# A change to a kernel

A Trainium2 kernel in Tile. Each change is traced through the code before it is run; then its result is given, and at the end why.

## The inputs

From the reference program:

~~~python
D_MODEL = 1024
BATCH = 1
SEQ = 256
DEPTH = 2
CHUNK = 64
MEM_LEN = 256
Q_BLOCK = 128
RMS_EPS = 1e-6
NEG_INF = -1e30
FOX_HEAD_DIM = 64
FOX_HEADS = (D_MODEL // 2) // FOX_HEAD_DIM
DIFF_QK_DIM = 64
DIFF_V_DIM = 2 * DIFF_QK_DIM
DIFF_HEADS = (D_MODEL // 2) // DIFF_V_DIM
ATTN_IN_WIDTH = 3 * FOX_HEADS * FOX_HEAD_DIM + FOX_HEADS + DIFF_HEADS * (4 * DIFF_QK_DIM + DIFF_V_DIM)
MLSTM_HEADS = 4
MLSTM_V_DIM = D_MODEL // MLSTM_HEADS
MLSTM_QK_DIM = MLSTM_V_DIM // 2
MLSTM_CONV = 4
MLSTM_IN_WIDTH = 2 * MLSTM_HEADS * MLSTM_QK_DIM + 2 * MLSTM_HEADS * MLSTM_V_DIM + 2 * MLSTM_HEADS
XATTN_HEADS = 4
XATTN_HEAD_DIM = D_MODEL // XATTN_HEADS
D_FF = 256 * math.ceil(8 * D_MODEL / 3 / 256)
FFN_CONV = 3
N_EVEN = (DEPTH + 1) // 2
N_ODD = DEPTH // 2
GRID_W = 64
CTX_LEN = 256
ROPE_BASE = 10000.0
EPS = 1e-6
MLA_HEADS = 8
MLA_NOPE = 64
MLA_ROPE = 32
MLA_QK = MLA_NOPE + MLA_ROPE
MLA_V = 64
MLA_Q_RANK = 384
MLA_KV_RANK = 256
GQA_HEADS = 8
GQA_KV_HEADS = 2
def setup_inputs(seed=0):
    out = dict(first_inputs(seed))
    for name, value in second_inputs(seed + 1).items():
        if name != "x":
            out[name + "_2"] = value
    return out
def setup_inputs(seed=0):
    import zlib
    import numpy as np
    out = dict(_drawn_inputs(seed))
    spreads = {}
    factors = {'mix_norm': 2.738,
     'xattn_norm': 8.0,
     'mem_norm': 8.0,
     'ffn_norm': 3.289,
     'diff_lk1': 8.0,
     'diff_lq2': 8.0,
     'diff_subln': 5.982,
     'mlstm_b_i': 64.0,
     'mlstm_head_norm': 8.0,
     'ffn_conv_b': 3.367,
     'final_norm': 2.994,
     'ctx_2': 3.317,
     'b_mod_2': 4.074,
     'g_norm1_2': 8.0,
     'g_norm2_2': 6.572,
     'g_cq_2': 8.0,
     'g_ckv_2': 8.0,
     'g_qn_mla_2': 8.0,
     'g_kn_mla_2': 8.0,
     'g_qn_gqa_2': 8.0,
     'g_kn_gqa_2': 8.0,
     'conv_b_2': 8.0}
    for name, (base, spread) in spreads.items():
        noise = np.random.default_rng([zlib.crc32(name.encode()), seed]).standard_normal(out[name].shape)
        drawn = base * np.exp(spread * noise) if base else spread * noise
        out[name] = __import__('jax').numpy.asarray(drawn.astype(out[name].dtype))
    for name, factor in factors.items():
        out[name] = (out[name] * factor).astype(out[name].dtype)
    return out
~~~

## The kernel

This version passes the check below. Parts that the changes do not touch are left out, as marked.

~~~python
import math
from contextlib import ExitStack
import concourse.bass as bass
import concourse.tile as tile
from concourse import mybir
F32 = mybir.dt.float32
F32R = mybir.dt.float32r
AF = mybir.ActivationFunctionType
ALU = mybir.AluOpType
AX = mybir.AxisListType
PSUM = bass.MemoryType.PSUM
P = 128
D = 1024
T = 256
FF = 2816
NF = FF // P
NEG = -1e30
EPS = 1e-6
class Xt:
    def __init__(self, hi, lo):
        self.hi, self.lo = hi, lo
class Net:
    def __init__(self, ctx, tc, a, out, taps=None):
        self.tc, self.nc, self.a, self.out, self.taps = tc, tc.nc, a, out, taps
        self.res = self.pool(ctx, "res", 1)
        self.sp = self.pool(ctx, "small", 3)
        self.rawp = self.pool(ctx, "raw", 2)
        self.hlp = self.pool(ctx, "hl", 3)
    def pool(self, ctx, name, bufs, **k):
        return ctx.enter_context(self.tc.tile_pool(name=name, bufs=bufs, **k))
    def scope(self, ctx, i, slots, roles, banks):
        self.ap = self.pool(ctx, f"act{i}", slots)
        self.banks = {t: self.pool(ctx, f"{t}{i}", n, space=PSUM) for t, n in banks}
        self.cp = self.pool(ctx, f"const{i}", 1)
        self.wp = self.pool(ctx, f"work{i}", 3)
        self.roles = {n: (r[0], k) for r, k in roles for n in r}
    def tap(self, name, t):
        if self.taps is not None and name in self.taps:
            self.nc.sync.dma_start(out=self.taps[name], in_=t)
    def slot(self, shape, dt=F32, name="s"):
        return self.ap.tile(shape, dt, name=name, tag="s")
    def work(self, shape, name, dt=F32):
        tag, bufs = self.roles[name]
        return self.wp.tile(shape, dt, name=name, tag=tag, bufs=bufs)
    def small(self, n, name):
        return self.sp.tile([P, n], F32, name=name, tag=f"{name}{n}")
    def bank(self, shape, tag="mm"):
        return self.banks[tag].tile(shape, F32, name=tag, tag=tag)
    def load(self, name, shape, pool=None, src=None):
        t = (pool or self.cp).tile(shape, F32, name=name, tag=name)
        self.nc.sync.dma_start(out=t, in_=self.a[name] if src is None else src)
        return t
    def stream(self, name, run=0, short=0):
        return Stream(self, self.a[name], run, short)
    def split(self, src, hi, lo):
        self.nc.scalar.copy(out=hi, in_=src)
        self.nc.vector.tensor_sub(out=lo, in0=src, in1=hi.bitcast(F32))
    def mm3(self, ps, whi, wlo, xhi, xlo, first, last):
        m = self.nc.tensor.matmul
        m(ps, whi, xhi, start=first, stop=False)
        m(ps, whi, xlo, start=False, stop=False)
        m(ps, wlo, xhi, start=False, stop=last)
    def mm3t(self, ps, xhi, xlo, whi, wlo, first, last):
        m = self.nc.tensor.matmul
        m(ps, xhi, whi, start=first, stop=False)
        m(ps, xhi, wlo, start=False, stop=False)
        m(ps, xlo, whi, start=False, stop=last)
    def feat(self, ps, st, ft, x, kt=8):
        hi, lo = st.unit(ft * kt // 8)
        o = (ft * kt % 8) * P
        for k in range(kt):
            w = slice(o + k * P, o + k * P + P)
            self.mm3(ps, hi[:, w], lo[:, w], x[k].hi, x[k].lo, k == 0, k == kt - 1)
    def feat_pairs(self, st, n, x, emit, base=0):
        for j in range(n // 2):
            ps = self.bank([P, 2, T])
            for s in range(2):
                self.feat(ps[:, s], st, base + 2 * j + s, x)
            emit(j, ps)
    def tok(self, st, base, x, nt, emit, width=256, per=4, wide=False):
        b = 1 if wide else 2
        ps = [self.bank([P, b, width], "acc") for _ in range(nt // b)]
        for k, v in enumerate(x):
            hi, lo = st.unit(base + k // per)
            w = slice((k % per) * width, (k % per) * width + width)
            for t in range(nt):
                s = slice(t * P, t * P + P)
                self.mm3t(ps[t // b][:, t % b], v.hi[:, s], v.lo[:, s], hi[:, w], lo[:, w],
                           k == 0 and t % b == 0, k == len(x) - 1 and t % b == b - 1)
        for s in range(nt // b):
            emit(s, ps[s])
    def sumsq(self, x, ss, t, h):
        junk = self.work([P, 512], "junk", mybir.dt.bfloat16)
        self.nc.scalar.activation(out=junk, in_=x[:, t, 512 * h:512 * h + 512], func=AF.Square,
                                  accum_out=ss[:, 2 * t + h:2 * t + h + 1])
    def power(self, out, in_):
        n = in_.shape[-1]
        self.nc.gpsimd.tensor_tensor(out=out, in0=in_, in1=self.mhalf[:, :n], op=ALU.pow)
    def new_xt(self):
        r = []
        for k in range(8):
            t = self.slot([P, 2, T], F32R, "xt")
            r.append(Xt(t[:, 0], t[:, 1]))
        return r
    def rstd(self, ss):
        v = self.small(2, "nv")
        s2 = ss.rearrange("p (t h) -> p h t", h=2)
        self.nc.vector.scalar_tensor_tensor(out=v, in0=s2[:, 0], scalar=D * EPS, in1=s2[:, 1], op0=ALU.add, op1=ALU.add)
        r = self.small(2, "nr")
        self.power(r, v)
        return r
    def norm(self, x, ss, gain, shift=None, dst=None):
        nc = self.nc
        r = self.rstd(ss)
        dst = dst or self.new_xt()
        for h in range(2):
            xs = []
            for t in range(2):
                s = self.work([P, 512], "xs")
                nc.vector.tensor_scalar(out=s, in0=x[:, t, 512 * h:512 * h + 512], scalar1=r[:, t:t + 1], scalar2=None, op0=ALU.mult)
                xs.append(s)
            for j in range(2):
                ps = self.bank([P, 2, T])
                for i in range(2):
                    for t in range(2):
                        f = 2 * j + i
                        nc.tensor.transpose(ps[:, i, t * P:t * P + P], xs[t][:, f * P:f * P + P], self.ident)
                for i in range(2):
                    f = 4 * h + 2 * j + i
                    self.evac(ps[:, i], dst[f], gain[:, f:f + 1], None if shift is None else shift[:, f:f + 1])
        return dst
    def evac(self, ps, d, scale=None, shift=None):
        nc = self.nc
        if shift is not None:
            w = self.work([P, ps.shape[-1]], "ev")
            nc.vector.tensor_scalar(out=w, in0=ps, scalar1=scale, scalar2=shift, op0=ALU.mult, op1=ALU.add)
            nc.scalar.copy(out=d.hi, in_=w)
            nc.vector.tensor_sub(out=d.lo, in0=w, in1=d.hi.bitcast(F32))
        elif scale is not None:
            nc.scalar.activation(out=d.hi, in_=ps, func=AF.Identity, scale=scale)
            nc.vector.scalar_tensor_tensor(out=d.lo, in0=ps, scalar=scale, in1=d.hi.bitcast(F32), op0=ALU.mult, op1=ALU.subtract)
        else:
            nc.scalar.copy(out=d.hi, in_=ps)
            nc.vector.tensor_sub(out=d.lo, in0=ps, in1=d.hi.bitcast(F32))
    def setup(self):
        nc, a = self.nc, self.a
        self.x = self.res.tile([P, 2, D], F32, name="x")
        for t in range(2):
            nc.sync.dma_start(out=self.x[:, t], in_=a["x"][t])
        self.gains = self.load("gains", [P, 13, 8], self.res)
        self.ident = self.load("ident", [P, P], self.res)
        self.mhalf = self.res.tile([P, 16], F32, name="mhalf")
        nc.gpsimd.memset(self.mhalf, -0.5)
        nc.vector.tensor_scalar(out=self.gains, in0=self.gains, scalar1=32.0, scalar2=None, op0=ALU.mult)
        self.ss = self.sums(self.x)
        self.bd = self.load("b_rows", [P, 16])
        self.tri = self.load("tri", [P, 2, T])
        self.mcausal = self.load("mcausal", [P, 384])
        self.mchunk = self.load("mchunk", [P, 384])
    def sums(self, x, pool=None, name=None):
        ss = self.small(4, "ss") if pool is None else pool.tile([P, 4], F32, name=name)
        for t in range(2):
            for h in range(2):
                self.sumsq(x, ss, t, h)
        return ss
    def row(self, i, n=8, o=0):
        return self.ident[o:o + n, o + i:o + i + 1].to_broadcast([n, P])
    def add_res(self, x, ss):
        def emit(c):
            def f(s, ps):
                d = x[:, :, 256 * c:256 * c + 256]
                self.nc.vector.tensor_add(out=d, in0=ps, in1=d)
                if c % 2:
                    for t in range(2):
                        self.sumsq(x, ss, t, c // 2)
            return f
        return emit
    def add_part(self, x, c):
        def f(s, ps):
            d = x[:, :, 256 * c:256 * c + 256]
            self.nc.vector.tensor_add(out=d, in0=ps, in1=d)
        return f
# ... lines 183 to 203 left out
    def log_sigmoid(self, z, n):
        nc = self.nc
        e, lo = self.small(n, "lse"), self.small(n, "lsl")
        nc.scalar.activation(out=e, in_=z, func=AF.Abs)
        nc.scalar.activation(out=e, in_=e, func=AF.Exp, scale=-1.0)
        nc.scalar.activation(out=e, in_=e, func=AF.Ln, bias=1.0)
        nc.vector.scalar_tensor_tensor(out=lo, in0=z, scalar=0.0, in1=e, op0=ALU.min, op1=ALU.subtract)
        return lo
    def pre_tok(self, wname, xt):
        nc = self.nc
        raw = self.wp.tile([P, 64], F32, name="w8", tag="w8", bufs=1)
        nc.sync.dma_start(out=raw, in_=self.a[wname])
        hi = self.wp.tile([P, 64], F32R, name="w8h", tag="w8h", bufs=1)
        lo = self.wp.tile([P, 64], F32R, name="w8l", tag="w8l", bufs=1)
# ... lines 218 to 224 left out
    def mixer0(self, fill):
# ... lines 226 to 235 left out
        fneg = self.cp.tile([8, T], F32, name="fneg")
# ... lines 237 to 239 left out
        junk = self.work([P, 64], "lamj")
# ... lines 241 to 246 left out
        nlam = self.cp.tile([P, 1], F32, name="nlam")
# ... lines 248 to 252 left out
        def vout(c):
            def f(s, ps):
                v[c] = self.slot([P, 2, T], name="v")
                nc.vector.tensor_copy(out=v[c], in_=ps)
            return f
        qk = {}
        def qkout(j, ps):
            qk[j] = self.slot([P, 2, T], name="qk")
            nc.scalar.copy(out=qk[j], in_=ps)
# ... lines 262 to 289 left out
        for h in range(4):
# ... lines 291 to 301 left out
            for n, s in enumerate(parts):
                nc.vector.tensor_scalar(out=es[1][:, s], in0=es[1][:, s], scalar1=rr[:, 2 + n:3 + n], scalar2=None, op0=ALU.mult)
                nc.vector.scalar_tensor_tensor(out=es[0][:, s], in0=es[0][:, s], scalar=rr[:, n:n + 1], in1=es[1][:, s],
                                               op0=ALU.mult, op1=ALU.add)
            pt = self.pt3(es[0])
            ops = self.bank([P, 2, P], "ao")
            vh = v[2 + h // 2][:, :, P * (h % 2):P * (h % 2) + P]
            nc.tensor.matmul(ops[:, 0], pt[:, 0:128], vh[:, 0], start=True, stop=True)
            nc.tensor.matmul(ops[:, 1], pt[:, 128:256], vh[:, 0], start=True, stop=False)
            nc.tensor.matmul(ops[:, 1], pt[:, 256:384], vh[:, 1], start=False, stop=True)
            ss = self.small(2, "dss")
            junk = self.work([P, 2, P], "mh")
            for t in range(2):
                nc.scalar.activation(out=junk[:, t], in_=ops[:, t], func=AF.Square, accum_out=ss[:, t:t + 1])
            nc.vector.tensor_scalar(out=ss, in0=ss, scalar1=128 * EPS, scalar2=None, op0=ALU.add)
            rd = self.small(2, "drd")
            self.power(rd, ss)
            for t in range(2):
                nc.vector.tensor_scalar(out=junk[:, t], in0=ops[:, t], scalar1=rd[:, t:t + 1], scalar2=None, op0=ALU.mult)
            tp = self.bank([P, T], "tp")
            for t in range(2):
                nc.tensor.transpose(tp[:, t * P:t * P + P], junk[:, t], self.ident)
            t = self.slot([P, 2, T], F32R, "o")
            o[4 + h] = Xt(t[:, 0], t[:, 1])
            self.evac(tp, o[4 + h], gsub)
        fill()
        self.ss = self.small(4, "ss")
        self.project("w_out0", o)
    def project(self, wname, o):
        emit = self.add_res(self.x, self.ss)
        st = self.stream(wname)
        for c in range(4):
            self.tok(st, 2 * c, o, 2, emit(c))
    def mem_setup(self):
        self.mem = self.res.tile([P, 2, D], F32, name="mem", tag="second")
        for t in range(2):
            self.nc.sync.dma_start(out=self.mem[:, t], in_=self.a["mem"][t])
        self.mss = self.sums(self.mem, self.res, "mss")
    def mem_kv(self, l):
        nc = self.nc
        xt = self.norm(self.mem, self.mss, self.gains[:, 4 * l + 2])
        k, v = [], []
        def kout(j, ps):
            t = self.slot([P, 2, T], name="mk")
            nc.scalar.copy(out=t, in_=ps)
            k.append(t)
        def vout(t, ps):
            s = self.slot([P, 2, T], name="mv")
            nc.vector.tensor_copy(out=s, in_=ps)
            v.append(s)
        def keys():
            self.feat_pairs(self.stream(f"w_mk{l}"), 8, xt, kout)
        def values():
            st = self.stream(f"w_mv{l}")
            for c in range(4):
                self.tok(st, 2 * c, xt, 2, vout)
        return (k, v), keys, values
    def xattn(self, l, fill):
        nc = self.nc
        xt = self.norm(self.x, self.ss, self.gains[:, 4 * l + 1])
        km, v = self.mkv[l]
        q = {}
        def qout(j, ps):
            q[j] = self.slot([P, 2, T], name="xq")
            nc.scalar.copy(out=q[j], in_=ps)
        self.feat_pairs(self.stream(f"w_xq{l}"), 8, xt, qout)
        o = [None] * 8
        for h in range(4):
            pt = self.work([P, 2, T], "pt")
            for t in range(2):
                s = slice(t * P, t * P + P)
                ps = self.bank([P, T], "at")
                for i in range(2):
                    nc.tensor.matmul(ps, q[h][:, i, s], km[h][:, i], start=(i == 0), stop=(i == 1))
                e, sm = self.softmax(ps, None, 0.0625, [slice(0, T)], "e")
                rs = self.small(1, "rs")
# ... lines 378 to 380 left out
                for i in range(2):
                    nc.tensor.transpose(tp[:, i], e[:, i * P:i * P + P], self.ident)
                nc.scalar.copy(out=pt[:, :, s], in_=tp)
            for i in range(2):
                ops = self.bank([P, T], "ao")
                for n in range(2):
                    nc.tensor.matmul(ops, v[h][:, n, i * P:i * P + P], pt[:, n], start=(n == 0), stop=(n == 1))
                t = self.slot([P, 2, T], F32R, "o")
                o[2 * h + i] = Xt(t[:, 0], t[:, 1])
                self.evac(ops, o[2 * h + i])
        fill()
        self.ss = self.small(4, "ss")
        self.project(f"w_xo{l}", o)
    def ffn1(self, l, side=None):
        nc = self.nc
        xt = self.norm(self.x, self.ss, self.gains[:, 4 * l + 3])
        self.ss = self.small(4, "ss")
        emit = self.add_res(self.x, self.ss)
        cw = self.wp.tile([P, 44, 4], F32, name="cw", tag="cw", bufs=1)
        nc.sync.dma_start(out=cw, in_=self.a[f"conv{l}"])
        up, down = self.stream(f"w_up{l}"), self.stream(f"w_dn{l}", 3, 768)
        for js in (range(0, 11), range(11, 22)):
            hs = []
            for j in js:
                if side and j % 2 == 0 and j < 16:
                    side()
                ps = self.bank([P, 2, T])
                ys = []
                for s in range(2):
                    self.feat(ps[:, s], up, 2 * j + s, xt)
                for s in range(2):
                    w = cw[:, 2 * j + s]
                    y = self.work([P, T], "y")
                    nc.scalar.activation(out=y, in_=ps[:, s], func=AF.Identity, scale=w[:, 2:3], bias=w[:, 3:4])
                    for k in (1, 2):
                        nc.vector.scalar_tensor_tensor(out=y[:, k:], in0=ps[:, s, :T - k], scalar=w[:, 2 - k:3 - k], in1=y[:, k:],
                                                       op0=ALU.mult, op1=ALU.add)
                    ys.append(y)
                g = self.work([P, T], "gg")
                nc.scalar.activation(out=g, in_=ys[0], func=AF.Gelu_apprx_tanh)
                h = self.work([P, T], "h")
                nc.vector.tensor_mul(out=h, in0=g, in1=ys[1])
                t = self.slot([P, 2, T], F32R, "hb")
                hs.append(Xt(t[:, 0], t[:, 1]))
                self.split(h, t[:, 0], t[:, 1])
            for c in range(4):
                self.tok(down, 6 * c + js[0] // 11 * 3, hs, 2, emit(c) if js[-1] == 21 else self.add_part(self.x, c))
    def mixer1(self, fill):
# ... lines 429 to 440 left out
        bt = self.cp.tile([P, 2, 4], F32, name="bt")
        ct = self.cp.tile([P, 2, 4], F32, name="ct")
# ... lines 443 to 447 left out
        crow = self.cp.tile([4, T], F32, name="crow")
# ... lines 449 to 465 left out
        def vout(t, ps):
            s = self.slot([P, 2, T], name="v")
            nc.vector.tensor_copy(out=s, in_=ps)
            v.append(s)
        def gout(t, ps):
            s = self.slot([P, 2, T], name="og")
            nc.scalar.activation(out=s, in_=ps, func=AF.Tanh, scale=0.5)
            nc.vector.tensor_scalar(out=s, in0=s, scalar1=1.0, scalar2=None, op0=ALU.add)
            og.append(s)
# ... lines 475 to 480 left out
        for h in range(4):
# ... lines 482 to 506 left out
            nc.vector.reciprocal(out=dn, in_=dn)
            pt = self.pt3(w)
            ops = self.bank([P, 2, T], "ao")
            nc.tensor.matmul(ops[:, 0], pt[:, 0:128], v[h][:, 0], start=True, stop=True)
            nc.tensor.matmul(ops[:, 1], pt[:, 128:256], v[h][:, 0], start=True, stop=False)
            nc.tensor.matmul(ops[:, 1], pt[:, 256:384], v[h][:, 1], start=False, stop=True)
            hh = self.work([P, 2, T], "mh")
            ss, rd = self.small(2, "mss"), self.small(2, "mrd")
            junk = self.work([P, T], "mj")
            for t in range(2):
                nc.vector.tensor_scalar(out=hh[:, t], in0=ops[:, t], scalar1=dn[:, t:t + 1], scalar2=None, op0=ALU.mult)
                nc.scalar.activation(out=junk, in_=hh[:, t], func=AF.Square, accum_out=ss[:, t:t + 1])
            nc.vector.tensor_scalar(out=ss, in0=ss, scalar1=T * EPS, scalar2=None, op0=ALU.add)
            self.power(rd, ss)
# ... lines 521 to 524 left out
            for i in range(2):
                for t in range(2):
                    nc.tensor.transpose(tp[:, i, t * P:t * P + P], hh[:, t, i * P:i * P + P], self.ident)
            for i in range(2):
                f = 2 * h + i
                t = self.slot([P, 2, T], F32R, "o")
                o[f] = Xt(t[:, 0], t[:, 1])
                self.evac(tp[:, i], o[f], gn[:, f:f + 1])
        fill()
        self.ss = self.small(4, "ss")
        self.project("w_out1", o)
    def modulation(self, l):
        nc = self.nc
        if l == 0:
            cc = self.load("cvec", [P, 8, 2], self.res)
            th = self.small(16, "cth")
            th3 = th.rearrange("p (k s) -> p k s", s=2)
            nc.scalar.activation(out=th3, in_=cc, func=AF.Tanh, scale=0.5)
            nc.vector.scalar_tensor_tensor(out=th3, in0=th3, scalar=1.0, in1=cc, op0=ALU.add, op1=ALU.mult)
            self.cs = self.res.tile([P, 8, 32], F32, name="cs")
            nc.gpsimd.memset(self.cs, 0.0)
            nc.vector.tensor_scalar(out=self.cs[:, :, :2], in0=th3, scalar1=0.5, scalar2=None, op0=ALU.mult)
        gates = self.res.tile([P, 512], F32, name="gates", tag=f"gates{l}")
        cols = {part: self.res.tile([P, 2, 8], F32, name="mc", tag=f"mc{l}{part}") for part in (0, 1, 3, 4)}
        def step():
            c3, k = f.n // 8, f.n % 8
            if f.n == 24:
                return
            f.n += 1
            if k == 0:
                f.row = self.work([P, 512], "mr")
                nc.sync.dma_start(out=f.row, in_=self.a[f"b_mod{l}"][c3])
                f.ps = self.bank([P, 512], "ao")
            raw = self.rawp.tile([P, 4, 512], F32, name="raw", tag="raw")
            nc.sync.dma_start(out=raw, in_=self.a[f"w_mod{l}"][c3, k])
            for j in range(4):
                nc.tensor.matmul(f.ps[32 * j:32 * j + 32], self.cs[:, k], raw[:, j], start=(k == 0), stop=(k == 7),
                                 tile_position=(0, 32 * j))
            if k < 7:
                return
            for h in range(2):
                s = slice(64 * h, 64 * h + 64)
                part = 2 * c3 + h
                r = f.row if part in cols else gates
                nc.vector.tensor_add(out=r[s], in0=f.ps[s], in1=f.row[s])
                if part not in cols:
                    continue
                for g in range(2):
                    q = slice(64 * h + 32 * g, 64 * h + 32 * g + 32)
                    tp = self.bank([P, 4, 32], "tp")
                    for n in range(4):
                        nc.tensor.transpose(tp[:, n], f.row[q, n * P:n * P + P], self.ident[q, q])
                    nc.vector.tensor_copy(out=cols[part][:, :, 4 * g:4 * g + 4], in_=tp[:, :, 0:2].rearrange("p f s -> p s f"))
            if c3 == 2:
                for i, part in enumerate((1, 4)):
                    g = self.gains[:, 9 + 2 * l + i].unsqueeze(1).to_broadcast([P, 2, 8])
                    nc.vector.scalar_tensor_tensor(out=cols[part], in0=cols[part], scalar=1.0, in1=g, op0=ALU.add, op1=ALU.mult)
        def f(n=1):
            for _ in range(n):
                step()
        f.n, f.result = 0, (cols, gates)
        return f
    def gate_rows(self, gates, i, streams):
        g = {}
        for s in streams:
            for h in range(2):
                o = 64 * i + 32 * h
                ps = self.bank([P, 512])
                self.nc.tensor.matmul(ps, self.row(s, 32, o), gates[o:o + 32], start=True, stop=True)
                g[s, h] = self.work([P, 512], "gt")
                self.nc.scalar.copy(out=g[s, h], in_=ps)
        return g
    def setup2(self):
        nc = self.nc
        self.xc = self.res.tile([P, 2, D], F32, name="xc", tag="second")
        for t in range(2):
            nc.sync.dma_start(out=self.xc[:, t], in_=self.a["ctx"][t])
        self.ssc = self.sums(self.xc)
        self.rope = self.load("rope", [P, 2, 2, 96])
        self.one = self.cp.tile([P, 1], F32, name="one")
        nc.gpsimd.memset(self.one, 1.0)
    def rope_table(self, g, o, n, name):
        nc = self.nc
        t = self.cp.tile([P, 2, 2, n], F32, name=name, tag=name)
        w = n // 2
        r = self.rope[:, :, :, 0:32] if n == 32 else self.rope[:, :, :, 32:96]
        bc = lambda v: v.unsqueeze(1).to_broadcast([P, 2, v.shape[-1]])
        g = g[:, o:o + n]
        nc.vector.tensor_tensor(out=t[:, 0], in0=r[:, 0], in1=bc(g), op=ALU.mult)
        nc.vector.tensor_tensor(out=t[:, 1, :, :w], in0=r[:, 1, :, :w], in1=bc(g[:, w:]), op=ALU.mult)
        nc.vector.tensor_tensor(out=t[:, 1, :, w:], in0=r[:, 1, :, w:], in1=bc(g[:, :w]), op=ALU.mult)
        return t
    def rotate(self, v, tab):
        nc = self.nc
        _, q, m, n = v.shape
        w = n // 2
        a, b = self.work([P, q, m, n], "ra"), self.work([P, q, m, n], "rb")
        bc = lambda u: u.unsqueeze(2).to_broadcast([P, q, m, u.shape[-1]])
        nc.gpsimd.tensor_tensor(out=a, in0=v, in1=bc(tab[:, 0]), op=ALU.mult)
        nc.vector.tensor_tensor(out=b[:, :, :, :w], in0=v[:, :, :, w:], in1=bc(tab[:, 1, :, :w]), op=ALU.mult)
        nc.vector.tensor_tensor(out=b[:, :, :, w:], in0=v[:, :, :, :w], in1=bc(tab[:, 1, :, w:]), op=ALU.mult)
        nc.vector.tensor_tensor(out=v, in0=a, in1=b, op=ALU.add)
# ... lines 627 to 629 left out
        sq = self.work([P, q, m, n], "sq")
# ... lines 631 to 642 left out
    def wide(self, w=512):
        if w == T:
            t = self.slot([P, 2, T], F32R, "hl")
            return Xt(t[:, 0], t[:, 1])
        return Xt(self.slot([P, 512], F32R, "wh"), self.slot([P, 512], F32R, "wl"))
    def part(self, xs, s):
        return [Xt(v.hi[:, s * T:s * T + T], v.lo[:, s * T:s * T + T]) for v in xs]
    def heads_t(self, k, dst, key, gain):
        nc = self.nc
        tp = self.bank([P, 4, P])
        for h in range(4):
            nc.tensor.transpose(tp[:96, h], k[:, h], self.ident)
        d = self.slot([P, 4, P], name="kq")[:96]
        nc.scalar.activation(out=d, in_=tp[:96], func=AF.Identity, scale=gain)
        dst[key] = d
    def latent(self, n, base, sf, x, nt, gc, eps):
        nc = self.nc
        w = nt * P
        z, sq = [], []
# ... lines 662 to 673 left out
        v, r = self.small(4, "lv"), self.cp.tile([P, 4], F32, name="lr", tag=f"lr{n}")
# ... lines 675 to 677 left out
    def layer2(self, l, mod, last):
# ... lines 679 to 683 left out
        ss = (1,) if last else (0, 1)
# ... lines 685 to 691 left out
        gr = self.cp.tile([P, 2], F32, name="gr", tag="gr")
# ... lines 693 to 699 left out
        def aout(s):
            def f(_, ps):
                t = f.t
                f.t += 1
                nc.vector.tensor_copy(out=vg[:, t], in_=ps[:, 0, 160:288])
                if t % 2 == 0:
                    kr[s] = self.cp.tile([P, 2, 1, 32], F32, name="kr", tag=f"kr{s}")
                    kx[s] = self.cp.tile([P, 2], F32, name="kx", tag=f"kx{s}")
                k1 = kr[s][:, t % 2, 0]
                nc.scalar.copy(out=k1, in_=ps[:, 0, 0:32])
                j = self.work([P, 32], "krj")
                nc.scalar.activation(out=j, in_=k1, func=AF.Square, accum_out=kx[s][:, t % 2:t % 2 + 1])
                if t == 3:
                    self.rotate(kr[s], tkm)
                k3 = ps[:, :, 32:160].rearrange("p t (m n) -> p t m n", n=64)
                r = self.head_rstd(k3, 64 * EPS)
                k = self.work([P, 1, 2, 64], "kg")
                nc.vector.tensor_tensor(out=k, in0=k3, in1=r.unsqueeze(3).to_broadcast([P, 1, 2, 64]), op=ALU.mult)
                if s:
                    self.rotate(k, tkg[:, :, t - 2:t - 1])
                tp = self.bank([P, P])
                nc.tensor.transpose(tp, k.rearrange("p t m n -> p (t m n)"), self.ident)
                if s:
                    nc.scalar.copy(out=ktg[:, t], in_=tp)
                else:
                    nc.scalar.activation(out=ktg[:, t], in_=tp, func=AF.Identity, scale=gc[:, 2:3])
# ... lines 726 to 733 left out
            def f(s, ps):
                p4 = ps.rearrange("p t (m n) -> p t m n", n=64)
                rs = rk[:, 2 * s:2 * s + 2]
                h = self.head_rstd(p4, 96 * EPS, rs, kx[s])
                h2 = self.small(8, "h2").rearrange("p (t m) -> p t m", m=4)
                nc.vector.tensor_tensor(out=h2, in0=h, in1=rs.unsqueeze(2).to_broadcast([P, 2, 4]), op=ALU.mult)
                for t in range(2):
                    k = self.work([P, 4, 96], "km")
                    nc.vector.tensor_tensor(out=k[:, :, :64], in0=p4[:, t], in1=h2[:, t].unsqueeze(2).to_broadcast([P, 4, 64]), op=ALU.mult)
                    nc.gpsimd.tensor_tensor(out=k[:, :, 64:], in0=kr[s][:, t].to_broadcast([P, 4, 32]),
                                            in1=h[:, t].unsqueeze(2).to_broadcast([P, 4, 32]), op=ALU.mult)
                    self.heads_t(k, kt, (2 * s + t, c), (gr if s else gc)[:96, 0:1])
            return f
        def vout(c):
            def f(s, ps):
                v[s, c] = self.slot([P, 2, T], name="vm")
                for t in range(2):
                    nc.scalar.activation(out=v[s, c][:, t], in_=ps[:, t], func=AF.Identity, scale=rk[:, 2 * s + t:2 * s + t + 1])
            return f
# ... lines 753 to 757 left out
            def f(_, ps):
                t = f.t
                f.t += 1
                p4 = ps.rearrange("p t (m n) -> p t m n", n=96)
                i = (ss.index(s) * 2 + t)
                rs = rq[:, i:i + 1]
                h = self.head_rstd(p4, 96 * EPS, rs)
                h2 = self.small(4, "h2")
                nc.vector.tensor_scalar(out=h2, in0=h[:, 0], scalar1=rs, scalar2=None, op0=ALU.mult)
                q = self.work([P, 1, 4, 96], "qm")
                nc.vector.tensor_tensor(out=q[:, 0], in0=p4[:, 0], in1=h2.unsqueeze(2).to_broadcast([P, 4, 96]), op=ALU.mult)
                if s:
                    self.rotate(q[:, :, :, 64:], tqm[:, :, t:t + 1])
                self.heads_t(q[:, 0], qt, (2 * s + t, half), (gr if s else gc)[:96, 1:2])
# ... lines 772 to 781 left out
            def f(i, ps):
                s = ss[i]
                p4 = ps.rearrange("p t (m n) -> p t m n", n=64)
                r = self.head_rstd(p4, 64 * EPS)
                q = self.work([P, 2, 4, 64], "qg")
                nc.vector.tensor_tensor(out=q, in0=p4, in1=r.unsqueeze(3).to_broadcast([P, 2, 4, 64]), op=ALU.mult)
                if s:
                    self.rotate(q, tqg)
                tp = self.bank([P, 2, 2, P])
                for t in range(2):
                    for j in range(2):
                        nc.tensor.transpose(tp[:, t, j], q[:, t, 2 * j:2 * j + 2].rearrange("p m n -> p (m n)"), self.ident)
                qtg[s, c] = self.slot([P, 2, 2, P], name="qtg")
                if s:
                    nc.scalar.copy(out=qtg[s, c], in_=tp)
                else:
                    nc.scalar.activation(out=qtg[s, c], in_=tp, func=AF.Identity, scale=gc[:, 3:4])
            return f
        sq = self.stream(f"w_q{l}")
# ... lines 801 to 810 left out
        side = None if last else self.modulation(l + 1)
# ... lines 812 to 846 left out
    def fourier(self, sf, xq, nq):
        nc = self.nc
        W = nq * P
        cc = self.wide(T)
        raw = self.work([P, T], "dr")
# ... lines 852 to 885 left out
    def merge(self, l, xq, ss):
        nc = self.nc
        W = 2 * len(ss) * P
        st = self.stream(f"w_gb{l}")
        def f(i, branch):
            o = []
            for b in branch:
                o.append(self.wide(W))
                self.split(b, o[-1].hi, o[-1].lo)
            first = not f.ys
            for n in range(8):
                ps = self.bank([P, W])
                self.feat(ps, st, 12 * i + 3 * (n // 2) + n % 2, xq)
                th = self.work([P, W], "th")
                nc.scalar.activation(out=th, in_=ps, func=AF.Tanh, scale=0.5)
                ps = self.bank([P, W])
                self.feat(ps, st, 2 * (12 * i + 3 * (n // 2) + 2) + n % 2, o, kt=4)
                if first:
                    f.ys.append(self.slot([P, W], name="y"))
                d = f.ys[n] if first else self.work([P, W], "yb")
                nc.vector.scalar_tensor_tensor(out=d, in0=th, scalar=1.0, in1=ps, op0=ALU.add, op1=ALU.mult)
                if not first:
                    nc.vector.tensor_add(out=f.ys[n], in0=f.ys[n], in1=d)
        f.ys = []
        return f
    def mix_out(self, l, gates, ys, ss):
        nc = self.nc
        W = 2 * len(ss) * P
        yx = []
        for y in ys:
            d = self.wide(W)
            nc.scalar.activation(out=d.hi, in_=y, func=AF.Identity, scale=0.5)
            nc.vector.scalar_tensor_tensor(out=d.lo, in0=y, scalar=0.5, in1=d.hi.bitcast(F32), op0=ALU.mult, op1=ALU.subtract)
            yx.append(d)
        gt = self.gate_rows(gates, 0, ss)
        self.new_sums(ss)
        so = self.stream(f"w_o{l}")
        for c in range(4):
            self.tok(so, 2 * c, yx, len(ss) * 2, self.gated(gt, c, ss))
    def new_sums(self, ss):
        self.ss = self.small(4, "ss")
        if 0 in ss:
            self.ssc = self.small(4, "ssc")
    def gated(self, gt, c, ss, sums=True, final=False):
        nc = self.nc
        def f(i, ps):
            s = ss[i]
            x, sm = ((self.xc, getattr(self, "ssc", None)), (self.x, self.ss))[s]
            w = self.work([P, 2, T], "gr")
            g = gt[s, c // 2][:, (c % 2) * T:(c % 2) * T + T]
            nc.vector.tensor_tensor(out=w, in0=ps, in1=g.unsqueeze(1).to_broadcast([P, 2, T]), op=ALU.mult)
            d = x[:, :, c * T:c * T + T]
            nc.vector.tensor_add(out=d, in0=d, in1=w)
            if final:
                nc.sync.dma_start(out=self.out[0, :, c * T:c * T + T].rearrange("(t p) c -> p t c", p=P), in_=d)
            elif sums and c % 2:
                for t in range(2):
                    self.sumsq(x, sm, t, c // 2)
        return f
    def ffn2(self, l, gates, cols, ss, last, side=None):
# ... lines 946 to 948 left out
        for s in ss:
            x, sm = ((self.xc, self.ssc), (self.x, self.ss))[s]
            self.norm(x, sm, cols[4][:, s], cols[3][:, s], self.part(xt, s) if ns == 2 else xt)
        cw = self.wp.tile([P, 22, 2, 4], F32, name="cw", tag="cw", bufs=1)
        nc.sync.dma_start(out=cw, in_=self.a[f"conv2_{l}"])
        nc.vector.tensor_scalar(out=cw[:, :, 1], in0=cw[:, :, 1], scalar1=0.5, scalar2=None, op0=ALU.mult)
        gt = self.gate_rows(gates, 1, ss)
        self.new_sums(ss)
        up, down = self.stream(f"w_up2_{l}"), self.stream(f"w_dn2_{l}", 3, 768)
        for js in (range(0, 11), range(11, 22)):
            hs = []
            for j in js:
                if side:
                    side(1 + (j > 19))
                ys = []
                for s in range(2):
# ... lines 965 to 971 left out
                    ys.append(y.rearrange("p s t -> p (s t)"))
                th = self.work([P, W], "th")
                nc.scalar.activation(out=th, in_=ys[0], func=AF.Tanh, scale=0.5)
                nc.vector.scalar_tensor_tensor(out=th, in0=th, scalar=1.0, in1=ys[0], op0=ALU.add, op1=ALU.mult)
                nc.vector.tensor_mul(out=th, in0=th, in1=ys[1])
                hs.append(self.wide(W))
                self.split(th, hs[-1].hi, hs[-1].lo)
            end = js[-1] == 21
            for c in range(4):
                self.tok(down, 6 * c + js[0] // 11 * 3, hs, 2 * ns, self.gated(gt, c, ss, end, last and end))
    def final_norm1(self):
        nc = self.nc
        r = self.rstd(self.ss)
        self.ss = self.small(4, "ss")
        for h in range(2):
            g = self.work([P, 512], "fg")
            nc.sync.dma_start(out=g, in_=self.a["fin_row"][:, 512 * h:512 * h + 512])
            nc.vector.tensor_scalar(out=g, in0=g, scalar1=32.0, scalar2=None, op0=ALU.mult)
            for t in range(2):
                d = self.x[:, t, 512 * h:512 * h + 512]
                nc.vector.scalar_tensor_tensor(out=d, in0=d, scalar=r[:, t:t + 1], in1=g, op0=ALU.mult, op1=ALU.mult)
                self.sumsq(self.x, self.ss, t, h)
    def pt3(self, e):
        tp = self.bank([P, 384], "tp")
        for n in range(3):
            self.nc.tensor.transpose(tp[:, n * P:n * P + P], e[:, [0, 128, 256][n]:[0, 128, 256][n] + P], self.ident)
        pt = self.work([P, 384], "pt")
        self.nc.scalar.copy(out=pt, in_=tp)
        return pt
class Stream:
    def __init__(self, net, ap, run=0, short=0):
        self.net, self.ap, self.done, self.raw = net, ap, {}, {}
        self.n, self.w = ap.shape[0], ap.shape[2]
        self.run, self.short = run, short
    def width(self, i):
        return self.short if self.run and i % self.run == self.run - 1 else self.w
    def unit(self, i):
        if i not in self.done:
            net, g = self.net, i // 2
            if g not in self.raw:
                raw = net.rawp.tile([P, 2, 1024], F32, name="raw", tag="raw")
# ... lines 1013 to 1019 left out
            hi = net.hlp.tile([P, 1024], F32R, name="hi", tag="hi")
            lo = net.hlp.tile([P, 1024], F32R, name="lo", tag="lo")
# ... lines 1022 to 1025 left out
def lay(i):
# ... lines 1027 to 1030 left out
    def fmode(w):
        k, n = w.shape
        return c(w.reshape(k // P, P, n // P, P).transpose(2, 1, 0, 3).reshape(-1, P, k))
    def tmode(w, width=256, per=4):
        k, n = w.shape
        kt = k // P
        return c(w.reshape(kt // per, per, P, n // width, width).transpose(3, 0, 2, 1, 4).reshape(-1, P, per * width))
    def down(w):
        z = np.zeros((P, w.shape[1]), w.dtype)
        return tmode(np.concatenate([w[:11 * P], z, w[11 * P:], z]))
    def cols(v):
        return v.reshape(-1, P).T
    def pairs(w):
        k, n = w.shape
        return fmode(w.reshape(k, 2, NF, P).transpose(0, 2, 1, 3).reshape(k, n))
    def convs(w, b):
        return c(np.concatenate([w, b[None]]).reshape(4, 2, NF, P).transpose(3, 2, 1, 0).reshape(P, 2 * NF, 4))
# ... lines 1048 to 1082 left out
    for l in range(2):
# ... lines 1084 to 1086 left out
        ckv, kr, kg, vg, cq, qg, fo, ga = np.split(w, np.cumsum([256, 32, 128, 128, 384, 512, 512]).tolist(), axis=1)
# ... lines 1088 to 1102 left out
        r[f"g_rows{l}"] = c(bc(np.concatenate([gk, gq, gkg, gqg])))
        pad = lambda v: np.concatenate([v, np.zeros(P - v.size, v.dtype)])
        r[f"g_cols{l}"] = c(np.concatenate([np.stack([pad(gk), pad(gq), np.tile(gkg, 2), np.tile(gqg, 2)], 1),
                                            cols(f("g_ckv_2")[l]), cols(f("g_cq_2")[l])], 1))
# ... lines 1107 to 1114 left out
    r["rope"] = c(np.concatenate(tabs, 2).reshape(2, P, 2, 96).transpose(1, 2, 0, 3).astype(np.float32))
    ang = lambda n: 2 * np.pi * (np.outer(np.arange(n), np.arange(n)) % n) / n
    r["dft_c"] = c((np.concatenate([np.cos(ang(P)), np.sin(ang(P))], 1) / math.sqrt(P)).astype(np.float32))
    r["dft_l"] = c((np.concatenate([np.cos(ang(T)), -np.sin(ang(T))], 1) / math.sqrt(T)).astype(np.float32).reshape(2, P, 512))
    r["ident"] = np.eye(P, dtype=np.float32)
    t = np.arange(T)
    r["tri"] = c((t[:, None] <= t[None, :]).astype(np.float32).reshape(2, P, T).transpose(1, 0, 2))
    m = lambda ok: c(np.where(np.concatenate([ok[:P, :P], ok[P:]], 1), 0, NEG).astype(np.float32))
    r["mcausal"] = m(t[None, :] <= t[:, None])
    r["mchunk"] = m(t[None, :] // 64 <= t[:, None] // 64)
    return r
def body(tc, a, out, taps=None, upto=99):
    with ExitStack() as ctx:
        net = Net(ctx, tc, a, out, taps)
        with ExitStack() as one:
            net.scope(one, 1, 42, ((("junk",), 2), (("xs",), 3), (("lg",), 2), (("e",), 3), (("e1",), 2), (("pt",), 2), (("mh",), 2),
                                   (("mj", "lamj"), 1), (("y",), 4), (("gg",), 2), (("h",), 2), (("mr", "fg"), 1)),
                      (("mm", 2), ("acc", 2), ("at", 2), ("tp", 1), ("ao", 1)))
            net.setup()
            net.mem_setup()
            net.mkv = {}
            def fill0():
                net.mkv[0], keys, values = net.mem_kv(0)
                keys()
                values()
            net.mixer0(fill0)
            net.tap("x0", net.x)
            later = []
            def fill1():
                net.mkv[1], keys, values = net.mem_kv(1)
                keys()
                later.append(values)
            net.xattn(0, fill1)
            net.tap("xa0", net.x)
            side = net.modulation(0)
            net.ffn1(0, side)
            net.tap("f0", net.x)
            net.mixer1(later[0])
            net.tap("x1", net.x)
            net.xattn(1, lambda: side(8))
            net.tap("xa1", net.x)
            net.ffn1(1, side)
            net.final_norm1()
            net.tap("fin", net.x)
        net.scope(ctx, 2, 39, ((("junk",), 1), (("xs",), 2), (("ev",), 3), (("e", "y", "dr"), 4), (("pt",), 3), (("oa",), 4), (("th", "yb", "zq"), 3),
                               (("sq", "gr"), 2), (("qg", "qm", "km", "kg", "krj", "ra", "rb", "gt"), 4), (("mr",), 1)),
                  (("mm", 2), ("acc", 2), ("at", 2), ("tp", 1), ("ao", 1)))
        net.setup2()
        mod = net.layer2(0, side.result, False)
        net.tap("b2f0", net.x)
        net.tap("b2cf0", net.xc)
        net.layer2(1, mod, True)
        net.tap("b2f1", net.x)
def kernel(**inputs):
    import concourse.bacc as _bacc
    from concourse.bass_utils import run_bass_kernel_spmd as _run
    nc = _bacc.Bacc("TRN2", target_bir_lowering=False, num_devices=1)
    arrays, aps = {}, {}
    for name, a in lay(inputs).items():
        arrays[f"in_{name}_dram"] = a
        aps[name] = nc.dram_tensor(f"in_{name}_dram", a.shape, mybir.dt.from_np(a.dtype), kind="ExternalInput").ap()
    out = nc.dram_tensor("out_0_dram", (1, T, D), F32, kind="ExternalOutput").ap()
    with tile.TileContext(nc) as tc:
        body(tc, aps, out)
    r = _run(nc, [arrays], core_ids=[0])
    return r.results[0]["out_0_dram"]
~~~

## The check

Each version is built for the chip and then run in the instruction-level simulator with its race detector on. The run must end, and the outputs must be finite and agree with the reference within bounds. A version can fail by a data race, a semaphore race, a deadlock, NaN or inf, wrong values, a read of memory that it has not written, or a refusal by the build. The simulator fills memory that was never written with NaN and refuses most reads of bytes that still belong to an earlier tile. Tile gives a tile its slot at its first write; tiles of one tag take their slots in the order in which the code first writes them, while other ready work may be reordered; a deadlock over slots is found when the kernel is built. The race detector takes semaphore waits and drains, with what follows from them, as order. Queue order serves between TensorE's matmuls and transposes, except in the row-tile case below; on another engine it does not order a compute instruction's write after an earlier compute instruction's read, whatever the distance. It also counts as data races, when nothing orders them, two engines on one PSUM bank and 32-partition quadrant, reads included; two matmuls from different row tiles of one tiling mode into one bank and quadrant; and two Pool instructions in which different Q7 cores both read or both write the same 16 partitions, the cores being counted from each operand's start partition. A wait on an engine's compute instruction covers its earlier compute instructions. Most reads of SBUF or PSUM bytes last written under another tensor's name are refused, padding included.

## Change 1, to the kernel above

~~~diff
--- before.py
+++ after.py
@@ -23,12 +23,12 @@
     def __init__(self, ctx, tc, a, out, taps=None):
         self.tc, self.nc, self.a, self.out, self.taps = tc, tc.nc, a, out, taps
         self.res = self.pool(ctx, "res", 1)
-        self.sp = self.pool(ctx, "small", 3)
-        self.rawp = self.pool(ctx, "raw", 2)
-        self.hlp = self.pool(ctx, "hl", 3)
     def pool(self, ctx, name, bufs, **k):
         return ctx.enter_context(self.tc.tile_pool(name=name, bufs=bufs, **k))
-    def scope(self, ctx, i, slots, roles, banks):
+    def scope(self, ctx, i, raws, splits, slots, roles, banks):
+        self.sp = self.pool(ctx, f"small{i}", 3)
+        self.rawp = self.pool(ctx, f"raw{i}", raws)
+        self.hlp = self.pool(ctx, f"hl{i}", splits)
         self.ap = self.pool(ctx, f"act{i}", slots)
         self.banks = {t: self.pool(ctx, f"{t}{i}", n, space=PSUM) for t, n in banks}
         self.cp = self.pool(ctx, f"const{i}", 1)
@@ -152,13 +152,13 @@
         self.mhalf = self.res.tile([P, 16], F32, name="mhalf")
         nc.gpsimd.memset(self.mhalf, -0.5)
         nc.vector.tensor_scalar(out=self.gains, in0=self.gains, scalar1=32.0, scalar2=None, op0=ALU.mult)
-        self.ss = self.sums(self.x)
+        self.ss = self.sums(self.x, "ss")
         self.bd = self.load("b_rows", [P, 16])
         self.tri = self.load("tri", [P, 2, T])
         self.mcausal = self.load("mcausal", [P, 384])
         self.mchunk = self.load("mchunk", [P, 384])
-    def sums(self, x, pool=None, name=None):
-        ss = self.small(4, "ss") if pool is None else pool.tile([P, 4], F32, name=name)
+    def sums(self, x, name):
+        ss = self.res.tile([P, 4], F32, name=name, tag=name)
         for t in range(2):
             for h in range(2):
                 self.sumsq(x, ss, t, h)
@@ -325,7 +325,7 @@
             o[4 + h] = Xt(t[:, 0], t[:, 1])
             self.evac(tp, o[4 + h], gsub)
         fill()
-        self.ss = self.small(4, "ss")
+        self.ss = self.res.tile([P, 4], F32, name="ss", tag="ss")
         self.project("w_out0", o)
     def project(self, wname, o):
         emit = self.add_res(self.x, self.ss)
@@ -336,7 +336,7 @@
         self.mem = self.res.tile([P, 2, D], F32, name="mem", tag="second")
         for t in range(2):
             self.nc.sync.dma_start(out=self.mem[:, t], in_=self.a["mem"][t])
-        self.mss = self.sums(self.mem, self.res, "mss")
+        self.mss = self.sums(self.mem, "mss")
     def mem_kv(self, l):
         nc = self.nc
         xt = self.norm(self.mem, self.mss, self.gains[:, 4 * l + 2])
@@ -389,12 +389,12 @@
                 o[2 * h + i] = Xt(t[:, 0], t[:, 1])
                 self.evac(ops, o[2 * h + i])
         fill()
-        self.ss = self.small(4, "ss")
+        self.ss = self.res.tile([P, 4], F32, name="ss", tag="ss")
         self.project(f"w_xo{l}", o)
     def ffn1(self, l, side=None):
         nc = self.nc
         xt = self.norm(self.x, self.ss, self.gains[:, 4 * l + 3])
-        self.ss = self.small(4, "ss")
+        self.ss = self.res.tile([P, 4], F32, name="ss", tag="ss")
         emit = self.add_res(self.x, self.ss)
         cw = self.wp.tile([P, 44, 4], F32, name="cw", tag="cw", bufs=1)
         nc.sync.dma_start(out=cw, in_=self.a[f"conv{l}"])
@@ -531,7 +531,7 @@
                 o[f] = Xt(t[:, 0], t[:, 1])
                 self.evac(tp[:, i], o[f], gn[:, f:f + 1])
         fill()
-        self.ss = self.small(4, "ss")
+        self.ss = self.res.tile([P, 4], F32, name="ss", tag="ss")
         self.project("w_out1", o)
     def modulation(self, l):
         nc = self.nc
@@ -599,7 +599,10 @@
         self.xc = self.res.tile([P, 2, D], F32, name="xc", tag="second")
         for t in range(2):
             nc.sync.dma_start(out=self.xc[:, t], in_=self.a["ctx"][t])
-        self.ssc = self.sums(self.xc)
+        self.ssc = self.sums(self.xc, "ssc")
+        self.consts2()
+    def consts2(self):
+        nc = self.nc
         self.rope = self.load("rope", [P, 2, 2, 96])
         self.one = self.cp.tile([P, 1], F32, name="one")
         nc.gpsimd.memset(self.one, 1.0)
@@ -923,9 +926,9 @@
         for c in range(4):
             self.tok(so, 2 * c, yx, len(ss) * 2, self.gated(gt, c, ss))
     def new_sums(self, ss):
-        self.ss = self.small(4, "ss")
+        self.ss = self.res.tile([P, 4], F32, name="ss", tag="ss")
         if 0 in ss:
-            self.ssc = self.small(4, "ssc")
+            self.ssc = self.res.tile([P, 4], F32, name="ssc", tag="ssc")
     def gated(self, gt, c, ss, sums=True, final=False):
         nc = self.nc
         def f(i, ps):
@@ -982,7 +985,7 @@
     def final_norm1(self):
         nc = self.nc
         r = self.rstd(self.ss)
-        self.ss = self.small(4, "ss")
+        self.ss = self.res.tile([P, 4], F32, name="ss", tag="ss")
         for h in range(2):
             g = self.work([P, 512], "fg")
             nc.sync.dma_start(out=g, in_=self.a["fin_row"][:, 512 * h:512 * h + 512])
@@ -1127,7 +1130,7 @@
     with ExitStack() as ctx:
         net = Net(ctx, tc, a, out, taps)
         with ExitStack() as one:
-            net.scope(one, 1, 42, ((("junk",), 2), (("xs",), 3), (("lg",), 2), (("e",), 3), (("e1",), 2), (("pt",), 2), (("mh",), 2),
+            net.scope(one, 1, 4, 4, 35, ((("junk",), 2), (("xs",), 3), (("lg",), 2), (("e",), 3), (("e1",), 2), (("pt",), 2), (("mh",), 2),
                                    (("mj", "lamj"), 1), (("y",), 4), (("gg",), 2), (("h",), 2), (("mr", "fg"), 1)),
                       (("mm", 2), ("acc", 2), ("at", 2), ("tp", 1), ("ao", 1)))
             net.setup()
@@ -1156,13 +1159,17 @@
             net.ffn1(1, side)
             net.final_norm1()
             net.tap("fin", net.x)
-        net.scope(ctx, 2, 39, ((("junk",), 1), (("xs",), 2), (("ev",), 3), (("e", "y", "dr"), 4), (("pt",), 3), (("oa",), 4), (("th", "yb", "zq"), 3),
-                               (("sq", "gr"), 2), (("qg", "qm", "km", "kg", "krj", "ra", "rb", "gt"), 4), (("mr",), 1)),
-                  (("mm", 2), ("acc", 2), ("at", 2), ("tp", 1), ("ao", 1)))
-        net.setup2()
-        mod = net.layer2(0, side.result, False)
-        net.tap("b2f0", net.x)
-        net.tap("b2cf0", net.xc)
+        roles = lambda n: ((("junk",), 1), (("xs",), 2), (("ev",), 3), (("e", "y", "dr"), n), (("pt",), 3), (("oa",), 4), (("th", "yb", "zq"), 3),
+                           (("sq", "gr"), 2), (("qg", "qm", "km", "kg", "krj", "ra", "rb", "gt"), 4), (("mr",), 1))
+        banks = (("mm", 2), ("acc", 2), ("at", 2), ("tp", 1), ("ao", 1))
+        with ExitStack() as two:
+            net.scope(two, 2, 2, 3, 39, roles(4), banks)
+            net.setup2()
+            mod = net.layer2(0, side.result, False)
+            net.tap("b2f0", net.x)
+            net.tap("b2cf0", net.xc)
+        net.scope(ctx, 3, 4, 4, 30, roles(4), banks)
+        net.consts2()
         net.layer2(1, mod, True)
         net.tap("b2f1", net.x)
 def kernel(**inputs):
~~~

### Trace

1. Hunks in order.
- `__init__` and `scope`: pools `small`, `raw`, `hl` move into `scope` as `small{i}`, `raw{i}`, `hl{i}`, with bufs 3, `raws`, `splits`.
- `setup`, `sums`, `mem_setup`: the sum tile is now always `self.res.tile([P, 4], ..., tag=name)`, tags `ss`, `mss`, `ssc`, one slot each.
- `mixer0`, `xattn`, `ffn1`, `mixer1`, `final_norm1`, `new_sums`: `self.ss` (and `self.ssc`) become `res` tiles of one slot, previously three.
- `setup2`: `ssc` in `res`; `rope` and `one` move to `consts2`.
- `body`: scope 1 goes to raw 4, hl 4, act 35 (was 2, 3, 42). Layer 0 of the second network gets scope 2 (2, 3, 39) inside a `with`; layer 1 gets scope 3 (4, 4, 30) and calls `consts2` again.

2. Scoped `small`: which small tile is read after its scope closes? Candidates are `ss`, `ssc`, `mss`, `th` of `modulation`, `nr`. `final_norm1` writes the last scope 1 `ss` through `sumsq`, and `layer2` reads it in scope 2; it is now `self.res.tile([P, 4], F32, name="ss", tag="ss")`, and `res` is opened in `__init__` on `ctx`, so it survives. `ssc` and `ss` from `ffn2` of layer 0 are read in scope 3; both come from `new_sums`, in `res`. `th` is consumed at once into `self.cs`, in `res`. `nr` is read within `norm` and `final_norm1`. Nothing printed leaks.

3. One slot for `ss`: can a new tile need a slot whose holder is still to be read later in the code? In `mixer0`, setup's tile is read by the norm before the new tile is made, and the first write comes from `add_res` at c=1 (`if c % 2`). In `ffn1`, `xt = self.norm(self.x, self.ss, ...)` precedes `self.ss = ...`. In `final_norm1`, `r = self.rstd(self.ss)` precedes the new tile, and `rstd` is the only reader. In `ffn2` the loop `self.norm(x, sm, ...)` precedes `self.new_sums(ss)`. In `mix_out` the old reader is the norm at the start of `layer2`; those lines are partly left out, but `gated` takes `self.ss` when called, after `new_sums`, so it writes the new one. Each old reader comes before the first write of the new tile, so the release does not wait on a later instruction.

4. Are all four columns written before `rstd` reads `s2[:, 0]` and `s2[:, 1]`? `sumsq` writes column `2 * t + h`: c=1 gives h=0 for t=0,1, hence columns 0 and 2; c=3 gives 1 and 3. In `ffn2`, sums is `end`, true for the second half only, again c=1 and c=3. In the last `ffn2`, `final` is true and `ss` is never written or read, so it claims nothing. `ssc` in layer 1: `if 0 in ss` is false for `(1,)`, so the tile of layer 0's `ffn2` stays current. Its four columns were written under that name.

5. `side` across scopes. `modulation(0)` uses `self.work`, `self.bank`, `self.rawp` of the scope current at the call. Calls: `ffn1(0)` with j even and below 16 gives 8; `side(8)` gives 16; `ffn1(1)` gives 24. All end in scope 1. `modulation(1)` in `ffn2` of layer 0: j 0 to 19 give 20, j 20 and 21 give 2 each, total 24, all in scope 2. Results `gates` and `cols` are `res` tiles with tags per l. Closed.

6. Constants for layer 1. `self.rope` and `self.one` lived in `cp` of scope 2. `consts2` writes both anew in scope 3 before `layer2(1, ...)`, by a DMA and a memset, under their own names. Other printed `cp` tiles (`gr`, `kr`, `kx`, `lr`, rope tables) are made inside each layer's call. `bd`, `tri` and the masks belong to scope 1, and no use of them is printed outside it. Closed on printed lines.

7. PSUM: each scope opens 2+2+2+1+1 = 8 banks. Scope 2 closes through `two` before scope 3 opens, so 8 are held at a time. Data written by other engines into reused memory is ordered by Tile, as at the old change from scope 1 to 2.

8. Act slots in scope 1 (35). Is there a moment that needs more? `xattn(0)`: km and v 8, q 4, o 8 make 20, plus `fill1`'s xt 8 and k 4, so 32. `ffn1(0)`: memory xt 8 is held for `later[0]` and k 4 for `xattn(1)`, xt 8, `hb` 11: 31. `mixer1`: held 12, xt 8, v 4, og 4, and 8 query/key feature tiles in pairs 4: 32; then o 8 replaces xt 8, again 32; `values` adds 4 after v, og and queries have died. All fit in 35, if the left-out lines of `mixer1` add no more than 3.

9. Act slots in scope 3 (30). `wide()` at width 512 takes two slots: 8 features of both streams take 16. `ffn2` for the last layer needs xt 8 and 11 `hb`-like tiles of one slot: 19. `mix_out` needs 8 + 8 = 16. `merge` needs 16 + 8 y + 4 o = 28. In layer 0 the largest printed case is `ffn2`: 16 + 22 = 38 of 39. For the MLA part the live set (latents, `kt`, `v`, `qt`) depends on left-out lines of `layer2`, `latent` and `attend`; with keys taken half by half it comes near 30, and it cannot be settled. This stays the main doubt for a deadlock.

10. Space, scope 1 growth: raw +16384, hl +8192, act −14336, net +10240 bytes. The Trainium skill, on SBUF, gives 224 KiB active and about 208 KiB (212992 bytes) usable. Printed parts after the change: raw 32768, hl 32768, act 71680; work about 39872 (junk 2048, xs 6144, lg 3072 and e 4608 and e1 3072 at 384 columns, pt 4096, mh 4096, mj 1024, y 4096, gg 2048, h 2048, mr 2048, w8 768, cw 704); `res` about 23600 (x and second 16384, gates 4096, cs 1024, the rest small); printed `cp` about 7300; `small` some 3000. That is about 211000. It fits with little room; left-out `cp` tiles could move it.

11. Space, scope 3 against scope 2: raw +16384, hl +8192, act −18432, net +6144. Tiles sized by `W` (`th`, `yb`, possibly `y` and `oa`) can shrink, since W falls from 512 to 256. Scope 2 itself cannot be summed from printed lines (`oa` and `y` are left out), so the total cannot be formed.

12. More raw and hl buffers: could extra depth create a hazard? `Stream.unit` takes tiles in the same order; four slots only delay reuse, and each stream is made within one layer. Queue order on the engines is unchanged. The `ss` slot is written by ScalarE `accum_out` after a VectorE read of the old tile, a pair on two engines for which Tile emits a wait.

13. Weighing: no printed line gives a certain fault. Dataflow across scopes is covered by `res` and by the second `consts2`. Remaining risks are a slot deadlock in scope 3 at 30 slots and lack of space in scopes 1 or 3, neither of which follows from printed lines. The riskiest new access is scope 3's read of `ssc`, closed by `self.ssc = self.res.tile([P, 4], F32, name="ssc", tag="ssc")`. The forecast is a pass, with moderate confidence.

Verdict before the run: it passes the check (chance of passing: 62 in 100).

### Result

The version deadlocked.

~~~text
DeadlockException: Deadlock detected!
Tile vm_19866 (needed by I-19867, InstActivation from kernel.py::754) is waiting for a slot of tag 's' of pool 'act3' (bufs=30); all of that tag's slots are held by kq_19699, kq_19709, kq_19730, kq_19740, kq_19791, kq_19801, kq_19822, kq_19832, ktg_19335, vg_19336, wh_19162, wh_19164, wh_19166, wh_19168, wh_19170, wh_19172, wh_19174, wh_19176, wh_19594, wh_19629, wl_19163, wl_19165, wl_19167, wl_19169, wl_19171, wl_19173, wl_19175, wl_19177, wl_19595, wl_19630.
Tile acc_19872 (needed by I-19878, InstMatmult from kernel.py::65) is waiting for a slot of tag 'acc' (without tag= or offset=, a tile's tag is its name) of pool 'acc3' (bufs=2); all of that tag's slots are held by acc_19834, acc_19835.
Tile mm_19978 (needed by I-19985, InstMatmult from kernel.py::60) is waiting for a slot of tag 'mm' (without tag= or offset=, a tile's tag is its name) of pool 'mm3' (bufs=2); all of that tag's slots are held by mm_19908, mm_19944.
Tile hi_20051 (needed by I-20053, InstTensorCopy from kernel.py::56) is waiting for a slot of tag 'hi' (without tag= or offset=, a tile's tag is its name) of pool 'hl3' (bufs=4); all of that tag's slots are held by hi_19874, hi_19981, hi_20029, hi_20039.
Tile raw_20590 (needed by I-20591, InstDMACopy from kernel.py::1018) is waiting for a slot of tag 'raw' (without tag= or offset=, a tile's tag is its name) of pool 'raw3' (bufs=4); all of that tag's slots are held by raw_19979, raw_20049, raw_20111, raw_20123.
If the tiles on a line above must be live at the same time, raise bufs= for their tag or give some of them another tag.
  line 1184, in kernel: with tile.TileContext(nc) as tc:
~~~

## Trying a fix

The message's first line has `act3` with all 30 slots held when the `vm` tile of `vout` asks for one: 20 are `wh`/`wl` (8 features of both streams, 16, plus two key/value latents, 4), 8 are `kq`, one each is `ktg` and `vg`. The values still need xt and latents, so the `v[s, c]` tiles take the live set past 30; all four counted on top of the 30 make at most 34. The change set this off by cutting scope 3 to 30. The `acc`, `mm`, `hi` and `raw` lines likely follow from it. After the latents die 30 stay, and the 384-wide query latent at 256 columns adds 3, then `kq` query tiles likely up to 4: 37. A repair can supply these slots and pay for them; the extra raw and split buffers bought by the cut are the place.

~~~diff
--- before.py
+++ after.py
@@ -1169,5 +1169,5 @@
             net.tap("b2f0", net.x)
             net.tap("b2cf0", net.xc)
-        net.scope(ctx, 3, 4, 4, 30, roles(4), banks)
+        net.scope(ctx, 3, 3, 3, 37, roles(4), banks)
         net.consts2()
         net.layer2(1, mod, True)
~~~

With 37 slots the counted 34 fit, and three remain for the query stage. Against scope 2, one more raw buffer costs 8192 bytes and two fewer slots return 4096; `th` at 256 columns returns 3072, so space stays close to scope 2's. The risk is a hidden peak above 37 in the left-out query or branch lines. Chance of passing: 66 in 100.

The patched version passed the check.

The run confirms that 37 slots suffice and that the space fits; the patched version was not run on a chip. It cures the fault but gives up scope 3's deeper splits and one of its two added raw buffers. The 37 rests on a guess at left-out query lines. The 3072 bytes put down for `th` are not shown either: it shares its tag with `zq`, whose lines are left out, and a tag's slots take the size of its largest tile. "The values still need xt": the features more likely wait for the queries. "three remain for the query stage": by its own cause, 37 less 30 leaves seven.

## Why change 1 failed

The rule, that a tile waits until a holder of its tag is released, comes from the message. Layer 1 is narrower in its queries and in what follows them, not in its keys and values: `ss = (1,) if last else (0, 1)`, yet `heads_t(k, kt, (2 * s + t, c), ...)` covers context and image. The message shows all eight key tiles held when the first value tile asks for a slot; the attention that likely holds them is in left-out lines. Before the change this layer ran with 39 slots.

On a chip. The build stops while the instructions are being ordered, so no program exists and nothing reaches a chip.

The trace in hindsight. Step 9 went wrong. It set 28 for `merge` and 19 for `ffn2`, then said the MLA set "comes near 30, and it cannot be settled", with "keys taken half by half". Printed lines gave most of the sum: `wide()` takes two slots by default, `MLA_KV_RANK = 256` gives two latent features, `kt` is keyed `(2 * s + t, c)`, and `v[s, c]` adds 4. With 16 for the features, which step 9 itself counted, that is 16 + 4 + 8 + 4 = 32 before `ktg` and `vg`, already over 30 if all are live together. The calls that decide this are left out; the message shows that features, latents and keys are held when the first value tile asks. Its eight `kq` tiles also show that the keys are not taken half by half. Step 13 named this deadlock as a risk and still forecast a pass. Step 12's "Queue order on the engines is unchanged" was not shown either: with more buffers, ready work may be ordered otherwise.

The space doubt of step 10 did not come true: the patched version keeps scope 1 unchanged and was built. As for that of step 11, the patched scope 3 takes 2048 bytes less than the failing one in these three pools, and it fits.

To carry over. When a change lowers the slot count of a tag for one layer, add up every tile of that tag live at its widest point; here features, latent, keys and values of both streams together already pass 30. A layer that drops one stream's queries can still hold that stream's keys and values.
